# A change to a kernel

A Trainium2 kernel in raw Bass. Each change is traced through the code before it is run; then its result is given, and at the end why.

## The inputs

From the reference program:

~~~python
D_MODEL = 1024
BATCH = 1
SEQ = 512
DEPTH = 1
CHUNK = 64
CONV_CH = 512
CONV_WIDTH = 31
N_HEADS = 8
HEAD_DIM = 64
N_KV = 2
ATTN_W = N_HEADS * HEAD_DIM
IDX_HEADS = 8
IDX_DIM = 32
TOPK_MAX = 256
Q_BLOCK = 128
REL_BUCKETS = 32
REL_MAX_DIST = 128
N_GROUPS = 4
EXPERTS_PER_GROUP = 8
N_EXPERTS = N_GROUPS * EXPERTS_PER_GROUP
EXPERT_FF = 256
TOP_IN_GROUP = 2
EPS = 1e-6
SPLITS = (2 * CONV_CH, ATTN_W, N_KV * HEAD_DIM, N_KV * HEAD_DIM,
          IDX_HEADS * IDX_DIM, IDX_DIM, IDX_HEADS, D_MODEL, D_MODEL)
IN_COLS = 2 * CONV_CH + ATTN_W + 2 * N_KV * HEAD_DIM + IDX_HEADS * IDX_DIM + IDX_DIM + IDX_HEADS + 2 * D_MODEL
kernel_name = "hybrid_conv_dsa_hmoe_block"
_drawn_inputs = setup_inputs
def setup_inputs(seed: int = 0) -> dict:
    key = jax.random.key(seed)
    ks = jax.random.split(key, 24)
    nrm = lambda k, shape, scale: jax.random.normal(k, shape, jnp.float32) * scale
    D = D_MODEL
    return {
        "x": nrm(ks[0], (BATCH, SEQ, D), 1.0),
        "g_mix": 1.0 + nrm(ks[1], (DEPTH, D), 0.01),
        "w_in": nrm(ks[2], (DEPTH, D, IN_COLS), D ** -0.5),
        "conv_w": nrm(ks[3], (DEPTH, CONV_WIDTH, CONV_CH), CONV_WIDTH ** -0.5),
        "conv_b": nrm(ks[4], (DEPTH, CONV_CH), 0.01),
        "conv_ln_g": 1.0 + nrm(ks[5], (DEPTH, CONV_CH), 0.01),
        "conv_ln_b": nrm(ks[6], (DEPTH, CONV_CH), 0.01),
        "w_conv_out": nrm(ks[7], (DEPTH, CONV_CH, D), CONV_CH ** -0.5),
        "w_attn_out": nrm(ks[8], (DEPTH, ATTN_W, D), ATTN_W ** -0.5),
        "w_out": nrm(ks[9], (DEPTH, D, D), D ** -0.5),
        "rel_bias": nrm(ks[10], (REL_BUCKETS, N_HEADS), 0.5),
        "g_ffn": 1.0 + nrm(ks[11], (DEPTH, D), 0.01),
        "w_group_router": nrm(ks[12], (DEPTH, D, N_GROUPS), D ** -0.5),
        "b_group_router": nrm(ks[13], (DEPTH, N_GROUPS), 0.01),
        "w_expert_router": nrm(ks[14], (DEPTH, N_GROUPS, D, EXPERTS_PER_GROUP), D ** -0.5),
        "b_expert_router": nrm(ks[15], (DEPTH, N_GROUPS, EXPERTS_PER_GROUP), 0.01),
        "w_e_gate": nrm(ks[16], (DEPTH, N_EXPERTS, D, EXPERT_FF), D ** -0.5),
        "w_e_up": nrm(ks[17], (DEPTH, N_EXPERTS, D, EXPERT_FF), D ** -0.5),
        "w_e_down": nrm(ks[18], (DEPTH, N_EXPERTS, EXPERT_FF, D), EXPERT_FF ** -0.5),
        "g_final": 1.0 + nrm(ks[19], (D,), 0.01),
    }
def setup_inputs(seed=0):
    import zlib
    import numpy as np
    out = dict(_drawn_inputs(seed))
    spreads = {}
    factors = {'conv_ln_g': 16.42,
     'conv_ln_b': 15.753,
     'b_group_router': 23.119,
     'b_expert_router': 15.564,
     'g_final': 32.144,
     'g_mix': 3.13,
     'conv_b': 2.685,
     'g_ffn': 5.189}
    for name, (base, spread) in spreads.items():
        noise = np.random.default_rng([zlib.crc32(name.encode()), seed]).standard_normal(out[name].shape)
        drawn = base * np.exp(spread * noise) if base else spread * noise
        out[name] = __import__('jax').numpy.asarray(drawn.astype(out[name].dtype))
    for name, factor in factors.items():
        out[name] = (out[name] * factor).astype(out[name].dtype)
    return out
~~~

## The kernel

This version passes the check below. Parts that the changes do not touch are left out, as marked.

~~~python
from contextlib import ExitStack
import numpy as np
import concourse.bass as bass
from concourse import mybir
F32 = mybir.dt.float32
BF16 = mybir.dt.bfloat16
F32R = mybir.dt.float32r
I32 = mybir.dt.int32
U32 = mybir.dt.uint32
ALU = mybir.AluOpType
ACT = mybir.ActivationFunctionType
AX = mybir.AxisListType.X
P = 128
BANK = 512
NEG = -3.0e38
MASKED = -1.0e30
EPS = 1e-6
CHUNK = 64
HEAD_DIM = 64
TOPK = 128
BIG_ROW = 4096
BUCKET_STARTS = [0, 1, 2, 3, 4, 5, 6, 7, 8, 12, 16, 23, 32, 46, 64, 91]
def bucket_runs(lowest, highest):
    ends = [s - 1 for s in BUCKET_STARTS[1:]] + [1 << 20]
    runs = []
    for k in range(15, -1, -1):
        runs.append((-ends[k], -max(BUCKET_STARTS[k], 1), 16 + k))
    for k in range(16):
        runs.append((BUCKET_STARTS[k], ends[k], k))
    clipped = [(max(a, lowest), min(b, highest), k) for a, b, k in runs]
    return [(a, b, k) for a, b, k in clipped if a <= b]
def descending(ap):
    (part, (step, n)) = ap.ap
    return bass.AP(ap.tensor, ap.offset + step * (n - 1), [part, [-step, n]])
def spread(ap, axis, n):
    shape = list(ap.shape)
    shape.insert(axis, n)
    return ap.unsqueeze(axis).to_broadcast(shape)
def build(nc, x, g_mix, w_in, conv_w, conv_b, conv_ln_g, conv_ln_b, w_conv_out, w_attn_out, w_out,
          rel_bias, g_ffn, w_gr, b_gr, w_er, b_er, w_e_gate, w_e_up, w_e_down, g_final, out):
    _, T, D = x.shape
    TB = T // P
    KD = D // P
    C = conv_w.shape[2]
    CC = C // P
    TAPS = conv_w.shape[1]
    PAD = TAPS - 1
    POOL_TAPS = 18
    H = rel_bias.shape[1]
    NG, EG = w_er.shape[1], w_er.shape[3]
    NE = NG * EG
    FF = w_e_gate.shape[3]
    SLOTS = 32
    PAIRS = NE // 2
    RING = 4
    SETS = 3
    MAXT = 48
    assert PAIRS + (2 * T - PAIRS) // SLOTS < MAXT
    IH, ID = 8, 32
    LW = NG + NE
# ... lines 61 to 63 left out
    NSMALL = ID + IH
    h2_dram = nc.dram_tensor("h2_rows", (T, D), F32).ap()
    y_dram = nc.dram_tensor("expert_rows", (2 * T, D), F32).ap()
    h2_halves = h2_dram.rearrange("t (u n) -> (t u) n", u=2)
    y_halves = y_dram.rearrange("t (u n) -> (t u) n", u=2)
    bias_dram = nc.dram_tensor("bias_by_distance", (H, 640), F32).ap()
    with ExitStack() as ctx:
        def sb(name, shape, dt=F32):
            return ctx.enter_context(nc.sbuf_tensor(name, shape, dt))
        def sem(name):
            return ctx.enter_context(nc.semaphore(name))
        bank = [ctx.enter_context(nc.psum_tensor(f"bank{i}", [P, BANK], F32)) for i in range(8)]
        REG = 2 * 3 * 2048
# ... lines 77 to 94 left out
        def part(name, shape, at_):
            return nc.alloc_sbuf_tensor_at(name, shape, F32R, offset=at_).ap()
# ... lines 97 to 133 left out
        MOFF = [0, 128, 384, 768]
# ... lines 135 to 139 left out
        before = sb("before", [P, P], BF16)
# ... lines 141 to 168 left out
        def piece(words):
            cut[0] += words
            return gluf[:, cut[0] - words:cut[0]]
# ... lines 172 to 240 left out
        names = """consts_ready ss_done var_ready rstd_ready h_ready cv_mm cv_ev xt_mm hhi_ready hlo_ready
            g_ready w_hi w_lo unit_mm unit_ev index_lo glu_done conv_step vt_mm vt_ev ix_mm ix_relu ix_acc
            mask_ready conv_ready ln_mm yc_ready sq_ready lnvar_ready lnstd_ready diag_ready z_ready silu_ready s_hi s_lo
            qk_mm lg_done nm_ready ex_done ri_ready p_ready pt_mm pt_ev pv_mm ot_ev o_hi o_lo gate_ready branch_ev
            merged m_hi m_lo wo_mm wo_ev h2_ready x2_mm x2_ev wr_ready
            rt_mm exp_in exp_out m_ready rank_mm oh_ready tab_mm tab_ready gu_half gu_mm silu_g hid_ready
            hidT_mm hidT_ev y_mm yev_a xg_mm xtev_a xtev_v idx_copy y_add diagw_ready col_ready late_ready place_mm place_ev late_mm late_add o_ready dve_chain pool_chain
            ys_free rows_ready xg_ready sidx_copy conv_pool order_ready""".split()
        S = {n: sem(n) for n in names}
# ... lines 250 to 253 left out
        NPROJ = 1 + 2 * len(pair_col)
        AO0, CO0, WO0 = NPROJ, NPROJ + KD, NPROJ + 2 * KD
        WO1 = WO0 + KD // 2
        NUNIT = WO0 + KD
        FREE0 = 20
        def unit_raw(u):
            if u == 0:
                return wsm
            if u < AO0:
                q = (u - 1) % 2
                return win[(u - 1) // 2 % 2][:, :, q * P:(q + 1) * P]
            if u < WO0:
                n = (u - AO0) % KD
                return (wao if u < CO0 else wco)[:, :, n * P:(n + 1) * P]
            hf, kp = divmod(u - WO0, 4)
            return wout[hf][:, 2 * kp:2 * kp + 2, :]
        def unit_part(u, part_):
            raw = unit_raw(u)
            k, n = raw.shape[1], raw.shape[2]
            if u >= WO1:
                q, r = divmod(u - WO1, 2)
                return (o_part, s_part)[q][:, r, 2 * part_:2 * part_ + 2, :]
            return w_part[:, u % 2, part_, 0:k * n].rearrange("p (k n) -> p k n", k=k)
        def pair_at(s):
            return (s % NG) * (EG // 2) + s // NG
        place_rank = list(range(SETS)) + [SETS + r for r in (5, 0, 6, 7, 1, 8, 9, 2, 10, 3, 11, 4, 12)]
        assert sorted(place_rank) == list(range(PAIRS))
        def x2_T(turn):
            t = turn % 7
            return bm[:, t, :] if t < 4 else kT[:, t - 4, :] if t < 6 else xg
# ... lines 284 to 286 left out
        def branch_bank(u):
            return bank[(2, 3, 4, 0)[(u - AO0) % 4]]
        def wo_bank(hf, b):
            return (2, 3, 4, 0)[b] if hf else (6, 7, 1, 5)[b]
        late_turns = [(b, n) for b in range(TB) for n in range(2)]
        late_banks = (3, 4, 0, 1, 5, 6, 7, 2)
        def y_row(b, c):
            return yrow[:, 2 * ((b + 2) % TB) + c, :]
        w_in2 = w_in[0].rearrange("(p k) n -> p k n", k=KD)
        @block.sync
        def _(sp):
# ... lines 298 to 332 left out
            wo_in = w_out[0].rearrange("(k p) n -> p k n", p=P)
            for hf, before_ in ((0, CO0), (1, WO0)):
                sp.wait_ge(S["w_lo"], before_)
                sp.dma_start(wout[hf], wo_in[:, :, hf * BANK:(hf + 1) * BANK]).then_inc(ld_wout[hf], 16)
            sp.wait_ge(S["o_lo"], CC)
            sp.dma_start(g_ffn_bc, g_ffn.to_broadcast([P, D])).then_inc(ld_gbc, 16)
            def load_expert(slot, pair, e, half):
                rows = slice(half * (D // 2), (half + 1) * (D // 2))
                for m, w in enumerate((w_e_gate, w_e_up)):
                    sp.dma_start(w_gu[slot][:, e, m, half, :, :],
                                 w[0, bass.ds(pair * 2 + e, 1), rows, :].rearrange("a (p k) f -> p (a k) f", k=KD // 2))\
                        .then_inc(ld_gu[slot], 16)
            def load_half(slot, pair, half):
                for e in range(2):
                    load_expert(slot, pair, e, half)
            def load_down(slot, pair):
                for e in range(2):
                    sp.dma_start(w_dn[slot][:, e, :, :],
                                 w_e_down[0, bass.ds(pair * 2 + e, 1)].rearrange("a (j p) n -> p (a j) n", j=2))\
                        .then_inc(ld_dn[slot], 16)
# ... lines 353 to 407 left out
            def link(ins):
                done[0] += 1
                ins.then_inc(S["pool_chain"], 1)
                pool.wait_ge(S["pool_chain"], done[0])
# ... lines 412 to 443 left out
            def split_lo(u):
                pool.wait_ge(S["w_hi"], u + 1)
                g.tensor_tensor(unit_part(u, 1), unit_raw(u), unit_part(u, 0).bitcast(F32), ALU.subtract)\
                    .then_inc(S["w_lo"], 1)
            def conv_tap(j):
                c = CC - 1
                if j:
                    pool.wait_ge(S["conv_pool"], j)
                    link(g.tensor_scalar(bm[:, 1, :], glu[:, c, j:j + T], cv[:, c, j:j + 1], None, ALU.mult))
                    ins = g.tensor_tensor(yv[:, c, :], bm[:, 1, :], yv[:, c, :], ALU.add)
                else:
                    pool.wait_ge(S["glu_done"], CC)
                    pool.wait_ge(S["cv_ev"], 1)
                    ins = g.tensor_scalar(yv[:, c, :], glu[:, c, 0:T], cv[:, c, 0:1], cv[:, c, TAPS:TAPS + 1],
                                          ALU.mult, ALU.add)
                ins.then_inc(S["conv_pool"], 1)
# ... lines 460 to 487 left out
            def hold(n, free=None):
                ins = g.tensor_tensor(carrier[:, n:n + 1], mhalf[:], mhalf[:], ALU.add)
                if free is not None:
                    ins.then_inc(free, 1)
# ... lines 492 to 495 left out
            def gather(t, u):
                g.tensor_copy(gi1[:, u:u + 1], gidx[:, bass.ds(t, 1)] if not isinstance(t, int) else gidx[:, t:t + 1])\
                    .then_inc(S["idx_copy"], 1)
                pool.wait_ge(S["idx_copy"], t)
                hold(0)
                g.indirect_dma_start(out=ring[:, u, :], out_offset=None, in_=h2_halves,
                                     in_offset=bass.IndirectOffsetOnAxis(ap=gi1[:, u:u + 1], axis=0),
                                     bounds_check=last_token, oob_is_err=False).then_inc(gathered[u], 16)
# ... lines 504 to 547 left out
        def _(pe):
# ... lines 549 to 569 left out
            def products(out_, a_parts, b_parts, start, stop):
                turns = ((0, 0), (0, 1), (1, 0))
                for x_, (p, q) in enumerate(turns):
                    last = mm(out_, a_parts[p], b_parts[q], start=start and x_ == 0, stop=stop and x_ == 2)
                return last
            def k_steps(u, ks):
                w = [unit_part(u, p) for p in range(2)]
                for k in ks:
                    if k == 0:
                        pe.wait_ge(S["w_lo"], u + 1)
                        if u >= 2:
                            pe.wait_ge(S["unit_ev"], u - 1)
                        if u in (2, 3, 4):
                            pe.wait_ge(S["index_lo"], u - 1)
                    last = products(bank[u % 2][0:w[0].shape[2], :], [w[0][:, k, :], w[1][:, k, :]],
                                    [h_hi[:, k, :], h_lo[:, k, :]], k == 0, k == KD - 1)
                    if k == KD - 1:
                        last.then_inc(S["unit_mm"], 1)
            def project(u):
                k_steps(u, range(KD))
            def index_products(group):
                b, hb = 1 + group // 2, group % 2
                n = P * (b + 1)
                for i in range(4):
                    turn = 4 * group + i
                    if turn >= 4:
                        pe.wait_ge(S["ix_relu"], turn - 3)
                    rows = slice(32 * i, 32 * i + 32)
                    products(bank[2 + i][:, 0:n], [qi_part[rows, p, hb, b * P:(b + 1) * P] for p in range(2)],
                             [ki_part[rows, p, 0:n] for p in range(2)], True, True).then_inc(S["ix_mm"], 1)
            for u in range(4):
                project(u)
            for b in range(TB):
                last = tr(bank[7][:, b * IH:(b + 1) * IH], wiT[:, b * P:(b + 1) * P], ident[0:IH, 0:IH])
            last.then_inc(S["vt_mm"], 1)
            pe.wait_ge(S["index_lo"], 3)
            index_products(0)
            project(4)
            index_products(1)
            project(5)
            pe.wait_ge(ld_rows, 64)
            pe.wait_ge(S["vt_ev"], 1)
            for c in range(CC):
                last = tr(bank[7][:, c * (TAPS + 3):(c + 1) * (TAPS + 3)], cvrow[:, c * P:(c + 1) * P],
                          ident[0:TAPS + 3, 0:TAPS + 3])
            last.then_inc(S["cv_mm"], 1)
            pe.wait_ge(S["unit_ev"], 5)
            for b in range(TB):
                last = tr(bank[6][:, b * P:(b + 1) * P], vT[:, b * P:(b + 1) * P], ident[:])
            last.then_inc(S["vt_mm"], 1)
            for group, units in ((2, (6,)), (3, (7, 8)), (4, (9,)), (5, range(10, FREE0 - 1))):
                index_products(group)
                for u in units:
                    project(u)
            def logits(i, heads):
                b, gr = attn[i]
                n = P * (b + 1)
                if i == 0:
                    pe.wait_ge(S["consts_ready"], 2)
                elif b:
                    pe.wait_ge(S["mask_ready"], b)
                for r in heads:
                    if r == 0 and i:
                        pe.wait_ge(S["lg_done"], 4 * i)
                    if r == 3:
                        pe.wait_ge(S["lg_done"], 4 * i + 1)
                    mm(bank[2 + r % 3][:, 0:n], ident_b[:], mask_b[:, MOFF[b]:MOFF[b] + n], start=True, stop=False)
                for r in heads:
                    h = 4 * gr + r
                    lo = HEAD_DIM * (h % 2)
                    mm(bank[2 + r % 3][:, 0:n], qT[lo:lo + HEAD_DIM, h // 2, b * P:(b + 1) * P],
                       kT[lo:lo + HEAD_DIM, gr, 0:n], start=False, stop=True).then_inc(S["qk_mm"], 1)
            pe.wait_ge(S["ix_relu"], 24)
            pe.wait_ge(S["vt_ev"], 2)
            steps = [FREE0 * KD]
            def fill(n):
                end = min(steps[0] + n, NPROJ * KD)
                while steps[0] < end:
                    u, k = divmod(steps[0], KD)
                    upto = min(KD, k + end - steps[0])
                    k_steps(u, range(k, upto))
                    steps[0] += upto - k
            def transpose_probs(i, s):
                pe.wait_ge(S["p_ready"], i + 1)
                pe.wait_ge(S["pt_ev"], tiles_before[i] + s)
                for r in range(4):
                    last = tr(bank[6][:, r * P:(r + 1) * P], prob[i % 2][:, r, s * P:(s + 1) * P], ident[:])
                last.then_inc(S["pt_mm"], 1)
            def heads_out(i):
                b, gr = attn[i]
                pe.wait_ge(S["pt_ev"], tiles_before[i + 1])
                if i:
                    pe.wait_ge(S["ot_ev"], i)
                for s in range(b + 1):
                    for par in range(2):
                        lo = HEAD_DIM * par
                        last = mm(bank[7][lo:lo + HEAD_DIM, 0:2 * P],
                                  vrow[:, s, gr * HEAD_DIM:(gr + 1) * HEAD_DIM], pT[:, s, par::2, :],
                                  start=(s == 0), stop=(s == b))
                last.then_inc(S["pv_mm"], 1)
            logits(0, (0, 1, 2))
            project(FREE0 - 1)
            fill(2)
            logits(0, (3,))
            fill(14)
            steps_at = ((6, 3, 0), (3, 3, 0), (3, 3, 0), (4, 2, 1), (3, 2, 0), (0, 3, 0), (3, 3, 6), (5, 1, 0))
            for i, (b, gr) in enumerate(attn):
                if i + 1 < len(attn):
                    logits(i + 1, (0, 1, 2))
                fill(steps_at[i][0])
                if i + 1 < len(attn):
                    logits(i + 1, (3,))
                for s in range(b + 1):
                    transpose_probs(i, s)
                    fill(steps_at[i][1])
                heads_out(i)
                fill(steps_at[i][2])
            fill(NPROJ * KD)
            def channel_mean():
                pe.wait_ge(S["conv_ready"], 1)
                pe.wait_ge(S["conv_pool"], POOL_TAPS)
                for c in range(CC):
                    last = mm(bank[6][:], ones[:], yv[:, c, :], start=(c == 0), stop=(c == CC - 1))
                last.then_inc(S["ln_mm"], 1)
            def channel_variance():
                pe.wait_ge(S["sq_ready"], CC)
                for b in range(TB):
                    for c in range(CC):
                        last = mm(bank[7][:, b:b + 1], sT[:, c, b * P:(b + 1) * P], ones[:, 0:1],
                                  start=(c == 0), stop=(c == CC - 1))
                last.then_inc(S["ln_mm"], 1)
            def spread_rstd():
                pe.wait_ge(S["diag_ready"], 1)
                mm(bank[7][:], ones[:], score, start=True, stop=True).then_inc(S["ln_mm"], 1)
            pe.wait_ge(S["lg_done"], 4 * len(attn))
            def branch_out(u, parts):
                pe.wait_ge(S["w_lo"], u + 1)
                turn = u - AO0
                if turn >= 4:
                    pe.wait_ge(S["branch_ev"], turn - 3)
                if turn == 3:
                    pe.wait_ge(S["unit_ev"], NPROJ)
                w = [unit_part(u, p) for p in range(2)]
                for c in range(CC):
                    last = products(branch_bank(u)[:], [w[0][:, c, :], w[1][:, c, :]],
                                    [parts[:, 0, c, :], parts[:, 1, c, :]], c == 0, c == CC - 1)
                last.then_inc(S["unit_mm"], 1)
            pe.wait_ge(S["o_lo"], CC)
            channel_mean()
            for u in range(AO0, CO0):
                branch_out(u, o_part)
                if u == AO0 + 1:
                    channel_variance()
                if u == AO0 + 4:
                    spread_rstd()
            pe.wait_ge(S["s_lo"], CC)
            for u in range(CO0, WO0):
                branch_out(u, s_part)
            def merged_products(hf, b, u, kk):
                k = 2 * (u - WO0) % KD + kk
                return products(bank[wo_bank(hf, b)][:],
                                [m_hi[:, k, b * P:(b + 1) * P], m_lo[:, k, b * P:(b + 1) * P]],
                                [unit_part(u, p)[:, kk, :] for p in range(2)], k == 0, k == KD - 1)
            pe.wait_ge(S["unit_ev"], NPROJ)
            for u in range(WO0, WO1):
                pe.wait_ge(S["w_lo"], u + 1)
                pe.wait_ge(S["m_lo"], 2 * (u - WO0) + 2)
                for b in range(TB):
                    for kk in range(2):
                        last = merged_products(0, b, u, kk)
                last.then_inc(S["unit_mm"], 1)
            pe.wait_ge(S["branch_ev"], 2 * KD)
            def merged_rest(b, units):
                for u in units:
                    if b == 0:
                        pe.wait_ge(S["w_lo"], u + 1)
                    for kk in range(2):
                        last = merged_products(1, b, u, kk)
                if u == NUNIT - 1:
                    last.then_inc(S["wo_mm"], 1)
            def transpose_x2(b, hf):
                turn = x2_turns.index((b, hf))
                pe.wait_ge(S["wo_ev"], TB * hf + b + 1)
                if turn >= 2:
                    pe.wait_ge(S["x2_ev"], turn - 1)
                for kk in range(4):
                    k = 4 * hf + kk
                    last = tr(bank[6 + turn % 2][:, kk * P:(kk + 1) * P], xr[:, b, k * P:(k + 1) * P], ident[:])
                last.then_inc(S["x2_mm"], 1)
            def router_logits(b, hf):
                turn = x2_turns.index((b, hf))
                pe.wait_ge(S["x2_ev"], turn + 1)
                for k in range(4 * hf, 4 * hf + 4):
                    last = mm(bank[1][:, b * LW:(b + 1) * LW], x2_T(turn)[:, (k - 4 * hf) * P:(k - 4 * hf + 1) * P], wr[:, k, :],
                              start=(k == 0), stop=(k == KD - 1))
                if (b, hf) == (TB - 1, 1):
                    last.then_inc(S["rt_mm"], 1)
            rest = range(WO1, NUNIT)
            merged_rest(0, rest)
            transpose_x2(0, 0)
            transpose_x2(1, 0)
            merged_rest(1, rest)
            transpose_x2(0, 1)
            transpose_x2(2, 0)
            merged_rest(2, rest[0:2])
            pe.wait_ge(S["wr_ready"], 1)
            pe.wait_ge(S["wo_ev"], TB)
            router_logits(0, 0)
            router_logits(0, 1)
            transpose_x2(3, 0)
            transpose_x2(1, 1)
            merged_rest(2, rest[2:4])
            router_logits(1, 0)
            router_logits(1, 1)
            merged_rest(3, rest[0:1])
            transpose_x2(2, 1)
            merged_rest(3, rest[1:3])
            router_logits(2, 0)
            router_logits(2, 1)
            merged_rest(3, rest[3:4])
            router_logits(3, 0)
            transpose_x2(3, 1)
            router_logits(3, 1)
            pe.wait_ge(S["m_ready"], 1)
            pe.wait_ge(S["wo_ev"], 2 * TB)
            flat = lambda a: a[:, :, :].rearrange("p b e -> p (b e)")
            mm(bank[2][:, 0:TB * NE], before[:], flat(Mb), start=True, stop=False)
            mm(bank[2][:, 0:TB * NE], ones_b[:], flat(Mpre), start=False, stop=True)
            mm(bank[3][:, 0:NE], ones_b[:], Mtot, start=True, stop=True).then_inc(S["rank_mm"], 1)
            pe.wait_ge(S["xg_ready"], 1)
            pe.wait_ge(S["h2_ready"], TB)
            pe.wait_ge(S["x2_ev"], 2 * TB)
            for k in range(KD // 2):
                for half in range(2):
                    for b in range(TB):
                        rows = h2row[:, b, half * BANK:(half + 1) * BANK].rearrange("p (q k) -> p k q", k=KD // 2)
                        to = bank[6 + k // 2][:, k % 2 * P:(k % 2 + 1) * P].rearrange("p (e u n) -> p u e n", e=2, u=2)
                        last = mm(to[:, half, :, :], rows[:, k, :], first_hit[:, b, :, :],
                                  start=(b == 0), stop=(b == TB - 1))
                if k % 2:
                    last.then_inc(S["xg_mm"], 1)
            pe.wait_ge(S["oh_ready"], 1)
            for cc in range(2 * TB):
                for c in range(4):
                    last = mm(bank[4][32 * c:32 * c + 32, 0:2 * MAXT], ohlo[:, cc, :],
                              ohv[:, cc, :, c // 2 * MAXT:(c // 2 + 1) * MAXT], start=(cc == 0),
                              stop=(cc == 2 * TB - 1))
            last.then_inc(S["tab_mm"], 1)
            def transpose_tile(t):
                pe.wait_ge(S["xg_ready"], t + 1)
                view = xg.rearrange("p (q k) -> p k q", k=KD // 2)
                for k in range(KD // 2):
                    last = tr(bank[6 + k // 2][:, k % 2 * P:(k % 2 + 1) * P], view[:, k, :], ident[:])
                    if k % 2:
                        last.then_inc(S["xg_mm"], 1)
            def pair_tiles(n, slot, turn):
                first = pe.value_load(tab[0:1, n:n + 1] if isinstance(n, int) else tab[0:1, bass.ds(n, 1)],
                                      min_val=0, max_val=MAXT - 1)
                end = pe.value_load(tab[0:1, n + 1:n + 2] if isinstance(n, int) else tab[0:1, bass.ds(n + 1, 1)],
                                    min_val=1, max_val=MAXT - 1)
                with pe.Fori(first, end) as t:
                    pe.wait_ge(ld_gu[slot], 128 * turn + 128)
                    pe.wait_ge(S["xtev_a"], t + 1)
                    pe.wait_ge(S["xtev_v"], t + 1)
                    pe.wait_ge(S["hid_ready"], t + 1)
                    for half in range(2):
                        for k in range(KD // 2):
                            for c in range(4):
                                e, j = divmod(c, 2)
                                at_ = 64 * e + 32 * half
                                last = mm(bank[0][32 * c:32 * c + 32, 0:FF], xTs[:, k, at_:at_ + 32],
                                          w_gu[slot][:, e, :, half, k, j * P:(j + 1) * P],
                                          start=(half == 0 and k == 0), stop=(half == 1 and k == KD // 2 - 1))
                        if half == 0:
                            last.then_inc(S["gu_half"], 1)
                    last.then_inc(S["gu_mm"], 1)
                    transpose_tile(t + 1)
                    pe.wait_ge(S["hid_ready"], t + 2)
                    pe.wait_ge(S["hidT_ev"], t + 1)
                    tr(bank[1][:, 0:P], hid, ident[:]).then_inc(S["hidT_mm"], 1)
                    pe.wait_ge(S["hidT_ev"], t + 2)
                    pe.wait_ge(S["yev_a"], t + 1)
                    pe.wait_ge(ld_dn[slot], 32 * turn + 32)
                    for j in range(2):
                        for c in range(4):
                            e, n = divmod(c, 2)
                            at_ = 64 * e + 32 * j
                            last = mm(bank[2][32 * c:32 * c + 32, :], hidT[:, at_:at_ + 32],
                                      w_dn[slot][:, e, j, n * BANK:(n + 1) * BANK],
                                      start=(j == 0), stop=(j == 1))
                    last.then_inc(S["y_mm"], 1)
            with pe.Fori(0, PAIRS // SETS) as i:
                for slot in range(SETS):
                    pair_tiles(SETS * i + slot, slot, i)
            for n in range(PAIRS // SETS * SETS, PAIRS):
                pair_tiles(n, n % SETS, n // SETS)
            early = pe.value_load(tab[0:1, PAIRS + 1:PAIRS + 2], min_val=PAIRS - 2, max_val=MAXT - 3)
            pe.wait_ge(S["col_ready"], 1)
            for b in range(TB):
                last = tr(bank[5][:, b * P:(b + 1) * P], col_w[:, b, :], ident[:])
            last.then_inc(S["place_mm"], 1)
            pe.wait_ge(S["diagw_ready"], 1)
            def weighted_row(b):
                pe.wait_ge(ld_y[b][1], 16)
                if b == 2:
                    pe.wait_ge(S["place_ev"], 1)
                    pe.wait_ge(S["xtev_a"], early + 3)
                    pe.wait_ge(S["xtev_v"], early + 3)
                for n in range(2):
                    mm(bank[late_banks[2 * b + n]][:], diag[:, b, :], y_row(b, 1)[:, n * BANK:(n + 1) * BANK],
                       start=True, stop=False)
            def late_rows(b):
                for n in range(2):
                    if late_banks[2 * b + n] == 2:
                        pe.wait_ge(S["yev_a"], early + 3)
                    mm(bank[late_banks[2 * b + n]][:], place[:, b * P:(b + 1) * P], late[:, n, :],
                       start=(b == TB - 1), stop=True).then_inc(S["late_mm"], 1)
            weighted_row(0)
            pe.wait_ge(S["yev_a"], early + 3)
            pe.wait_ge(S["place_ev"], 1)
            late_rows(0)
            weighted_row(1)
            late_rows(1)
            weighted_row(2)
            late_rows(2)
            late_rows(3)
        @block.scalar
        def _(act):
            a = nc.scalar.activation
            act.dma_start(gmix, g_mix.to_broadcast([P, D])).then_inc(ld_gmix, 16)
            def split_hi(u):
                if u == 0:
                    act.wait_ge(ld_small, 16)
                elif u < AO0:
                    p = (u - 1) // 2
                    act.wait_ge(ld_win[p % 2], 16 * (p // 2) + 16)
                elif u < CO0:
                    act.wait_ge(ld_wao, 16)
                elif u < WO0:
                    act.wait_ge(ld_wco, 16)
                else:
                    act.wait_ge(ld_wout[(u - WO0) // 4], 16)
                if u >= WO1:
                    act.wait_ge(S["unit_mm"], CO0 if u < WO1 + 2 else WO0)
                elif u >= 2:
                    act.wait_ge(S["unit_mm"], u - 1)
                a(unit_part(u, 0), unit_raw(u), ACT.Copy).then_inc(S["w_hi"], 1)
            def unit_out(u):
                act.wait_ge(S["unit_mm"], u + 1)
                src = bank[u % 2]
                if u == 0:
                    for i in range(4):
                        a(ki_part[32 * i:32 * i + 32, 0, :], src[0:ID, :], ACT.Copy)
                    last = a(wiT, src[ID:ID + IH, :], ACT.Copy)
                elif u < 3:
                    last = a(qi_part[:, 0, u - 1, :], src[:], ACT.Copy)
                elif u == 3:
                    for gr in range(2):
                        for lo in range(2):
                            last = a(kT[64 * lo:64 * lo + 64, gr, :], src[64 * gr:64 * gr + 64, :], ACT.Copy)
                elif u == 4:
                    last = a(vT, src[:], ACT.Copy)
                elif u < 9:
                    last = a(qT[:, u - 5, :], src[:], ACT.Copy, scale=HEAD_DIM ** -0.5)
                elif u < 13:
                    last = a(glu[:, u - 9, PAD:PAD + T], src[:], ACT.Copy)
                elif u < 17:
                    last = a(sig[:, u - 13, :], src[:], ACT.Sigmoid)
                elif u < 25:
                    last = a(gB[:, u - 17, :], src[:], ACT.Copy)
                else:
                    last = a(gA[:, u - 25, :], src[:], ACT.Copy)
                last.then_inc(S["unit_ev"], 1)
            def step(u):
                split_hi(u + 2)
                unit_out(u)
            def index_relu(group):
                n = P * (2 + group // 2)
                for i in range(4):
                    turn = 4 * group + i
                    act.wait_ge(S["ix_mm"], turn + 1)
                    if turn >= 8:
                        act.wait_ge(S["ix_acc"], turn - 7)
                    a(relu[:, turn % 8, 0:n], bank[2 + i][:, 0:n], ACT.Relu).then_inc(S["ix_relu"], 1)
            for b in range(TB):
                act.wait_ge(ld_x[b], 16)
                a(gflat[:, b * D:(b + 1) * D], xr[:, b, :], ACT.Square, accum_out=ss[:, 0, b:b + 1])\
                    .then_inc(S["ss_done"], 1)
            for n in range(2 * TB):
                if n == 4:
                    split_hi(0)
                    split_hi(1)
                act.wait_ge(S["xt_mm"], n + 1)
                b, kh = n // 2, n % 2
                a(h_hi[:, 4 * kh:4 * kh + 4, b * P:(b + 1) * P],
                  bank[4 + n % 4][:].rearrange("p (k n) -> p k n", k=4), ACT.Copy).then_inc(S["hhi_ready"], 1)
            act.wait_ge(S["ss_done"], TB)
            for u in range(4):
                step(u)
            act.wait_ge(S["vt_mm"], 1)
            a(wi[:, :, :].rearrange("p b h -> p (b h)"), bank[7][:, 0:TB * IH], ACT.Copy,
              scale=float(ID * IH) ** -0.5).then_inc(S["vt_ev"], 1)
            index_relu(0)
            step(4)
            index_relu(1)
            step(5)
            act.wait_ge(S["cv_mm"], 1)
            a(cv[:, :, :].rearrange("p c n -> p (c n)"), bank[7][:, 0:CC * (TAPS + 3)], ACT.Copy)\
                .then_inc(S["cv_ev"], 1)
            act.wait_ge(S["vt_mm"], 2)
            a(vrow[:, :, :].rearrange("p b n -> p (b n)"), bank[6][:], ACT.Copy).then_inc(S["vt_ev"], 1)
            for group, units in ((2, (6,)), (3, (7, 8)), (4, (9,)), (5, range(10, FREE0))):
                index_relu(group)
                for u in units:
                    step(u)
            def exps(i, heads=range(4)):
                n = P * (attn[i][0] + 1)
                act.wait_ge(S["nm_ready"], i + 1)
                for r in heads:
                    last = a(prob[i % 2][:, r, 0:n], prob[i % 2][:, r, 0:n], ACT.Exp, bias=nm[:, i % 2, r:r + 1],
                             accum_out=sm[:, i % 2, r:r + 1])
                if 3 in heads:
                    last.then_inc(S["ex_done"], 1)
            def normalise(i):
                n = P * (attn[i][0] + 1)
                act.wait_ge(S["ri_ready"], i + 1)
                for r in range(4):
                    last = a(prob[i % 2][:, r, 0:n], prob[i % 2][:, r, 0:n], ACT.Copy, scale=ri[:, i % 2, r:r + 1])
                last.then_inc(S["p_ready"], 1)
            def probs_T(i, s):
                act.wait_ge(S["pt_mm"], tiles_before[i] + s + 1)
                if i and s == 0:
                    act.wait_ge(S["pv_mm"], i)
                a(pT[:, s, :, :].rearrange("p r n -> p (r n)"), bank[6][:], ACT.Copy).then_inc(S["pt_ev"], 1)
            def attn_high(gr):
                act.wait_ge(S["ot_ev"], len(attn) - 1 + gr)
                for c in range(2 * gr, 2 * gr + 2):
                    a(o_part[:, 0, c, :], oT[:, c, :], ACT.Copy).then_inc(S["o_hi"], 1)
            def gate(chunks, units):
                act.wait_ge(S["unit_ev"], units)
                a(chunks, chunks, ACT.Sigmoid).then_inc(S["gate_ready"], 1)
# ... lines 1011 to 1102 left out
            def x2_square(b):
                act.wait_ge(S["wo_ev"], TB + b + 1)
                a(h2row[:, b, :], xr[:, b, :], ACT.Square,
                  accum_out=ss[:, 1, b:b + 1]).then_inc(S["ss_done"], 1)
                act.wait_ge(S["ss_done"], TB + b + 1)
            def x2_out(turn):
                act.wait_ge(S["x2_mm"], turn + 1)
                a(x2_T(turn), bank[6 + turn % 2][:], ACT.Copy).then_inc(S["x2_ev"], 1)
# ... lines 1111 to 1126 left out
            def rows_T(t):
                act.wait_ge(S["xg_mm"], 2 * t + 1)
                a(xTs[:, 0:2, :].rearrange("p k n -> p (k n)"), bank[6][:, 0:2 * P], ACT.Copy).then_inc(S["xtev_a"], 1)
# ... lines 1130 to 1137 left out
            def hidden_gate(t):
                act.wait_ge(S["gu_mm"], t + 1)
                act.wait_ge(S["hid_ready"], t + 1)
                a(sil, bank[0][:, 0:P], ACT.Silu).then_inc(S["silu_g"], 1)
                rows_T(t + 1)
                act.wait_ge(S["y_mm"], t + 1)
# ... lines 1144 to 1161 left out
        def _(dve):
            v = nc.vector
            done = [0]
            def link(ins):
                done[0] += 1
                ins.then_inc(S["dve_chain"], 1)
                dve.wait_ge(S["dve_chain"], done[0])
            def mean_square(which, b):
                dve.wait_ge(S["ss_done"], TB * which + b + 1)
                v.tensor_scalar(ss[:, which, b:b + 1], ss[:, which, b:b + 1], 1.0 / D, EPS, ALU.mult, ALU.add)\
                    .then_inc(S["var_ready"], 1)
            dve.wait_ge(ld_gmix, 16)
            def h_low(n):
                dve.wait_ge(S["hhi_ready"], n + 1)
                b, kh = n // 2, n % 2
                at_ = (slice(None), slice(4 * kh, 4 * kh + 4), slice(b * P, (b + 1) * P))
                v.tensor_tensor(h_lo[at_], bank[4 + n % 4][:].rearrange("p (k n) -> p k n", k=4),
                                h_hi[at_].bitcast(F32), ALU.subtract).then_inc(S["hlo_ready"], 1)
# ... lines 1180 to 1234 left out
            HALF = T // 2
            taps_done = [0]
            acc = bank[5]
            def conv_half(n, hf):
                c, j = divmod(n, TAPS)
                if c == CC - 1:
                    j += POOL_TAPS
                cols = slice(hf * HALF, (hf + 1) * HALF)
                shifted = glu[:, c, hf * HALF + j:(hf + 1) * HALF + j]
                out_ = acc[:, cols] if j < TAPS - 1 else yv[:, c, cols]
                so_far = yv[:, c, cols] if c == CC - 1 and j == POOL_TAPS else acc[:, cols]
                if n:
                    dve.wait_ge(S["conv_step"], 2 * n + hf - 1)
                if c == CC - 1 and j == POOL_TAPS and hf == 0:
                    dve.wait_ge(S["conv_pool"], POOL_TAPS)
                if j == 0:
# ... lines 1251 to 1254 left out
            def conv_piece(taps):
                for n in range(taps_done[0], taps_done[0] + taps):
                    for hf in range(2):
                        conv_half(n, hf)
                taps_done[0] += taps
            def logits_out(i, heads):
# ... lines 1261 to 1275 left out
            def outputs_out(i):
                b, gr = attn[i]
                dve.wait_ge(S["pv_mm"], i + 1)
                v.tensor_copy(oT[:, 2 * gr:2 * gr + 2, b * P:(b + 1) * P],
                              bank[7][:, 0:2 * P].rearrange("p (j n) -> p j n", j=2)).then_inc(S["ot_ev"], 1)
# ... lines 1281 to 1283 left out
            def inverse_sums(i):
                dve.wait_ge(S["ex_done"], i + 1)
                v.reciprocal(ri[:, i % 2, :], sm[:, i % 2, :]).then_inc(S["ri_ready"], 1)
            def attn_low(gr):
                for c in range(2 * gr, 2 * gr + 2):
                    dve.wait_ge(S["o_hi"], c + 1)
                    v.tensor_tensor(o_part[:, 1, c, :], oT[:, c, :], o_part[:, 0, c, :].bitcast(F32), ALU.subtract)\
                        .then_inc(S["o_lo"], 1)
# ... lines 1292 to 1312 left out
            def attn_branch(n):
                dve.wait_ge(S["gate_ready"], 1 + n // 4)
                dve.wait_ge(S["unit_mm"], AO0 + n + 1)
                v.tensor_tensor(gB[:, n, :], gB[:, n, :], branch_bank(AO0 + n)[:], ALU.mult)\
                    .then_inc(S["branch_ev"], 1)
# ... lines 1318 to 1339 left out
            def merged_low(n):
                dve.wait_ge(S["m_hi"], n + 1)
                v.tensor_tensor(m_lo[:, n, :], gA[:, n, :], m_hi[:, n, :].bitcast(F32), ALU.subtract)\
                    .then_inc(S["m_lo"], 1)
# ... lines 1344 to 1355 left out
            for gr in range(NG):
                last = v.tensor_tensor(wr[:, :, NG + gr * EG:NG + (gr + 1) * EG], wr_e[:, gr, :, :],
                                       spread(gffn_T[:], 2, EG), ALU.mult)
            last.then_inc(S["wr_ready"], 1)
            dve.wait_ge(ld_gbc, 16)
            def residual(hf, b):
                v.tensor_tensor(xr[:, b, hf * BANK:(hf + 1) * BANK], xr[:, b, hf * BANK:(hf + 1) * BANK],
                                bank[wo_bank(hf, b)][:], ALU.add).then_inc(S["wo_ev"], 1)
            dve.wait_ge(S["unit_mm"], WO0 + 4)
            for b in range(TB):
# ... lines 1366 to 1371 left out
                    v.tensor_copy(x2_T(2 * TB - 1), bank[7][:]).then_inc(S["x2_ev"], 1)
# ... lines 1373 to 1383 left out
            def first_max(val, d, mxo, eqw, one, n):
                link(v.tensor_reduce(mxo, val, AX, ALU.max))
                link(v.tensor_tensor(d, val, spread(mxo, 2, n), ALU.subtract))
                link(v.scalar_tensor_tensor(eqw, d, 0.0, spread(rev[:, EG - n:EG], 1, TB), ALU.is_equal, ALU.mult))
                link(v.tensor_reduce(gs[:, 0, :], eqw, AX, ALU.max))
                link(v.tensor_tensor(one, eqw, spread(gs[:, 0, :], 2, n), ALU.is_equal))
# ... lines 1390 to 1494 left out
            def rows_T(t):
                dve.wait_ge(S["xg_mm"], 2 * t + 2)
                v.tensor_copy(xTs[:, 2:4, :].rearrange("p k n -> p (k n)"), bank[7][:, 0:2 * P])\
                    .then_inc(S["xtev_v"], 1)
            dve.wait_ge(S["tab_ready"], 2)
            def next_rows(t):
                dve.wait_ge(S["rows_ready"], t + 1)
                v.tensor_copy(xg, ring[:, (t + 1) % RING, :]).then_inc(S["xg_ready"], 1)
            def hidden(t):
                dve.wait_ge(S["silu_g"], t + 1)
                dve.wait_ge(S["hidT_mm"], t + 1)
                v.tensor_tensor(hid, sil, bank[0][:, P:2 * P], ALU.mult).then_inc(S["hid_ready"], 1)
                rows_T(t + 1)
                dve.wait_ge(S["hidT_mm"], t + 2)
                v.tensor_copy(hidT, bank[1][:, 0:P]).then_inc(S["hidT_ev"], 1)
# ... lines 1510 to 1512 left out
            def add_row(b, c):
                dve.wait_ge(ld_y[b][c], 16)
                v.scalar_tensor_tensor(xr[:, b, :], y_row(b, c), wts[:, c, b:b + 1],
                                       xr[:, b, :], ALU.mult, ALU.add).then_inc(S["y_add"], 1)
                dve.wait_ge(S["y_add"], b + c + 1)
            def add_late(k):
                b, n = late_turns[k]
                dve.wait_ge(S["late_mm"], k + 1)
                v.tensor_tensor(xr[:, b, n * BANK:(n + 1) * BANK], xr[:, b, n * BANK:(n + 1) * BANK],
                                bank[late_banks[k]][:], ALU.add).then_inc(S["late_add"], 1)
            def scale_out(b, cols):
                dve.wait_ge(S["rstd_ready"], 2 * TB + b + 1)
                v.scalar_tensor_tensor(xr[:, b, cols], xr[:, b, cols], rs[:, 2, b:b + 1], g_final_bc[:, cols],
                                       ALU.mult, ALU.mult).then_inc(S["o_ready"], 1)
# ... lines 1527 to 1550 left out
_INS = ["x", "g_mix", "w_in", "conv_w", "conv_b", "conv_ln_g", "conv_ln_b", "w_conv_out", "w_attn_out", "w_out",
        "rel_bias", "g_ffn", "w_group_router", "b_group_router", "w_expert_router", "b_expert_router",
        "w_e_gate", "w_e_up", "w_e_down", "g_final"]
def kernel(**inputs):
# ... lines 1555 to 1558 left out
    for name in _INS:
        a = np.ascontiguousarray(inputs[name])
        arrays[f"in_{name}"] = a
        args.append(nc.dram_tensor(f"in_{name}", a.shape, mybir.dt.from_np(a.dtype), kind="ExternalInput").ap())
    shape = tuple(inputs["x"].shape)
    args.append(nc.dram_tensor("out_0", shape, F32, kind="ExternalOutput").ap())
# ... lines 1565 to 1568 left out
~~~

## The check

Each version is built for the chip and then run in the instruction-level simulator with its race detector on. The run must end, and the outputs must be finite and agree with the reference within bounds. A version can fail by a data race, a semaphore race, a deadlock, NaN or inf, wrong values, a read of memory that it has not written, or a refusal by the build. The simulator fills memory that was never written with NaN and refuses most reads of bytes that still belong to an earlier tile.

## Change 1, to the kernel above

~~~diff
--- before.py
+++ after.py
@@ -772,24 +772,19 @@
             transpose_x2(0, 1)
             transpose_x2(2, 0)
             merged_rest(2, rest[0:2])
-            pe.wait_ge(S["wr_ready"], 1)
-            pe.wait_ge(S["wo_ev"], TB)
-            router_logits(0, 0)
-            router_logits(0, 1)
             transpose_x2(3, 0)
             transpose_x2(1, 1)
             merged_rest(2, rest[2:4])
-            router_logits(1, 0)
-            router_logits(1, 1)
             merged_rest(3, rest[0:1])
             transpose_x2(2, 1)
-            merged_rest(3, rest[1:3])
-            router_logits(2, 0)
-            router_logits(2, 1)
-            merged_rest(3, rest[3:4])
-            router_logits(3, 0)
-            transpose_x2(3, 1)
-            router_logits(3, 1)
+            merged_rest(3, rest[1:4])
+            pe.wait_ge(S["wr_ready"], 1)
+            pe.wait_ge(S["wo_ev"], TB)
+            for b in range(TB):
+                for hf in range(2):
+                    if (b, hf) == (2, 0):
+                        transpose_x2(TB - 1, 1)
+                    router_logits(b, hf)
             pe.wait_ge(S["m_ready"], 1)
             pe.wait_ge(S["wo_ev"], 2 * TB)
             flat = lambda a: a[:, :, :].rearrange("p b e -> p (b e)")
~~~

### Trace

1. The diff, in order.
 - Hunk part a removes the waits `wr_ready >= 1` and `wo_ev >= TB`, and `router_logits(0, 0)` and `(0, 1)`, from before `transpose_x2(3, 0)`.
 - Part b removes `router_logits(1, *)` from after `merged_rest(2, rest[2:4])`.
 - Part c joins `merged_rest(3, rest[1:3])` and `merged_rest(3, rest[3:4])` into `rest[1:4]`. It also removes `router_logits(2, *)`, `router_logits(3, *)` and the old place of `transpose_x2(3, 1)`.
 - Part d puts back the two waits and a loop over (b, hf), with `transpose_x2(TB - 1, 1)` just before `router_logits(2, 0)`.
 - Touched: bank 1, banks 6 and 7, bank 0 (`wo_bank(1,3)`), the `x2_T` buffers, and `x2_mm`, `x2_ev`, `wo_ev`, `wo_mm`, `rt_mm`.

2. Turn numbers. The definition of `x2_turns` is left out. `transpose_x2` picks its bank by `turn % 2` and waits for `x2_ev >= turn - 1`, and consumers count `x2_mm` in turn order. The turns therefore follow the PE's call order: (0,0)=0, (1,0)=1, (0,1)=2, (2,0)=3, (3,0)=4, (1,1)=5, (2,1)=6, (3,1)=7. The call order of the transposes is the same after the change, so the increments of `x2_mm` keep their meaning.

3. Accumulation in bank 1. Each b owns columns `b*LW:(b+1)*LW`; `start` is at k=0 (hf=0) and `stop` at k=7 (hf=1). A start clears the bits of the whole bank in the written quadrants, as the Trainium skill's PSUM page says, so no two groups may be open together. The new order is (0,0),(0,1),(1,0),(1,1),(2,0),(2,1),(3,0),(3,1), and each group ends before the next starts. The transpose between (1,1) and (2,0) goes to bank 7, not bank 1, so the sums survive.

4. Is bank 1 free at `router_logits(0,0)`? It is `wo_bank(0,2)`, read by `residual(0,2)`. The moved wait `wo_ev >= 4` stands before the first logits, and `wr` is covered by `wr_ready >= 1` in the same place.

5. Joined `merged_rest(3, rest[1:4])`. For b=3 there is no `w_lo` wait; b=0 waited for units WO1 to NUNIT-1 earlier on the same queue. Bank 0 receives k=4..7, then 0..3 by `2*(u-WO0) % KD`: u=WO1 gives 8%8=0, the start, and the last unit gives k=6,7, the stop. The split of the range changes nothing, and `wo_mm` still rises once at u=NUNIT-1. (The k order is simply 0..7 over the four rest units; the "4..7, then 0..3" just written is wrong.)

6. Buffers held longer. `x2_T(turn)` is bm[0..3] for turns 0..3, kT[0..1] for 4 and 5, xg for 6, and bm[0] again for turn 7. Does the copy of turn 7 overwrite turn 0 before `router_logits(0,0)` reads it? That read is issued before `transpose_x2(3,1)`, matmuls complete in program order by the Trainium skill's TensorE page, and the copy needs the eighth transpose's output. The last `x2_mm` increment is therefore later than the read. The other seven buffers are distinct, so holding them until the loop costs nothing.

7. Bank 7 at turn 7. Its previous user is turn 5, copied out by the ScalarE. `transpose_x2` waits `x2_ev >= turn - 1 = 6`, and at that point only turns 0..6 can have contributed. Turns 0..6 are copied by one FIFO engine, so 6 means turns 0..5 are copied.

8. Progress. `transpose_x2(3,1)` waits `wo_ev >= 4 + 3 + 1 = 8`, which needs `residual(1,3)`, which needs the fourth `wo_mm`; that now comes before it. Before the change, the fourth `wo_mm` came after `router_logits(2,1)` and its `x2_ev >= 7`, so the ScalarE was able to copy turn 6 without it. No new cycle appears.

9. Who increments `x2_ev`? There are two engines. The ScalarE's `x2_out` has `a(x2_T(turn), bank[6 + turn % 2][:], ACT.Copy).then_inc(S["x2_ev"], 1)`. The VectorE has `v.tensor_copy(x2_T(2 * TB - 1), bank[7][:]).then_inc(S["x2_ev"], 1)`, which is turn 7. Turns 0..6 belong to the ScalarE.

10. What kept the two apart before? The old queue was `router_logits(2, 1)` with turn 6 and wait `x2_ev >= 7`, then `router_logits(3, 0)`, then `transpose_x2(3, 1)`. The VectorE's increment needs the output of that transpose, so it could only come after the PE had seen 7. The seventh increment was always the ScalarE's turn 6.

11. After the change. PE waits on `x2_ev` before `transpose_x2(3,1)`: the earlier transposes at most 5, router (0,0) 1, (0,1) 3, (1,0) 2, (1,1) 6, and the transpose's own 6. None asks for 7. The transpose then runs and `x2_mm` becomes 8. At that moment the ScalarE may still owe the copy of turn 6 from bank 6 to `xg`, while the VectorE is free to copy bank 7 to bm[0]. Both increment `x2_ev` from 6.

12. Which wait is exposed? `router_logits(2, 0)` is turn 3 and waits 4: safe. `router_logits(2, 1)` is turn 6 and waits `x2_ev >= 7`. Either increment meets it. If the VectorE's comes first, the PE reads `xg` while the ScalarE's write to it is unordered. The wait of 8 in `router_logits(3, 1)` comes too late for that read.

13. Does another path order the ScalarE's turn 6 before the VectorE's turn 7 copy? `wo_ev >= 8` is raised by the VectorE's residuals, which need `wo_mm` and not `x2_ev`. The PE's `transpose_x2(2,1)` precedes only the start of the ScalarE's copy. The VectorE lines just before its copy (1366 to 1371) and the ScalarE's calling order (1111 to 1126) are left out; an `ss_done` wait there could add an order, but no printed line does.

14. Weighing. Buffers, banks, accumulation groups and progress hold. The fault is the wait `x2_ev >= 7`, which increments of two engines can now meet because `transpose_x2(3,1)` was moved ahead of the wait that separated them. In time the ScalarE's copy likely finishes early, so values would probably be right, but a race detector judges order and not luck. The unordered access to `xg` follows from the same ambiguous wait, and with the ScalarE's copy early the semaphore race is likely met first. The forecast is a semaphore race on `x2_ev`, with the unseen lines as the remaining doubt.

Verdict before the run: it fails with a semaphore race (chance of passing: 14 in 100).

### Result

The version failed with a semaphore race.

~~~text
SemaphoreRace: DVE (I-5445) increments semaphore 199:x2_ev from 7 to 8 and is not ordered after PE (I-3219)'s wait for it >= 7, which can be met by Activation (I-4285) (incremented it to 7) and also by this update: on hardware the wait may pass after either.
~~~

## Trying a fix

Step 12 found it: the PE's wait for `x2_ev` >= 7 is `router_logits(2, 1)`; the Activation's update to 7 and the DVE's from 7 to 8 can each meet it. The PE must see 7 before `transpose_x2(TB - 1, 1)`; a wait there leaves the new order.

~~~diff
--- before.py
+++ after.py
@@ -784,4 +784,5 @@
                 for hf in range(2):
                     if (b, hf) == (2, 0):
+                        pe.wait_ge(S["x2_ev"], 2 * TB - 1)
                         transpose_x2(TB - 1, 1)
                     router_logits(b, hf)
~~~

The DVE's copy needs the transpose that now follows the wait for 7, so its increment is ordered after that wait, and the later wait of `router_logits(2, 1)` is already met. Turn 6 is transposed earlier on the PE, and the original also required 7 before turn 7, so a deadlock is unlikely. The remaining risk is a fault in the moved `wr_ready` and `wo_ev` waits that the first message hid; a pass is expected. Chance of passing: 88 in 100.

The patched version passed the check.

The pass confirms the patch: the DVE's increment is now ordered after a PE wait for 7 (the patched version was not run on a chip). That the DVE waits for the transpose rests on left-out lines. "The PE must see 7" is too strong: a DVE wait for 7 before `v.tensor_copy(x2_T(2 * TB - 1), bank[7][:])` would also order it. The patch gives up overlap of turn 6's copy with turn 7's transpose.

## Why change 1 failed

Where every increment is 1, as on `x2_ev`, an increment that a wait for at least a count did not count must be ordered after that wait or after the increments that it counted. Before the change, `router_logits(2, 1)` stood ahead of `transpose_x2(3, 1)` on the PE's queue and supplied the first order. A chip could be harmed too (not run): a semaphore only counts, so the PE could read `xg` before turn 6 is copied.

The trace in hindsight. The forecast was right, and steps 9 to 12 decided it.

Step 6 is false in "The other seven buffers are distinct": `x2_T` has seven buffers in all (four in `bm`, two in `kT`, and `xg`), so there are six others. The conclusion there holds. Step 5 corrected its own k order; 0 to 7 is right.

Step 2 inferred `x2_turns` from call order, since its definition is left out; the reported increments agree. Step 13's doubt is settled: an order of the VectorE's increment after the ScalarE's would have made the wait safe, so the report shows that the left-out lines supply none. The access race on `xg` in step 14 was not reported; it hangs on the same wait, which in the patched version only follows an earlier wait for the same count.

To carry over. When instructions or waits are moved and two engines raise one semaphore, check for each wait on it that every increment that the wait does not count is still ordered, directly or through other waits, after that wait or after the increments that it counts.
